# A change to a kernel

A Trainium2 kernel in Tile for eight cores. Each change is traced through the code before it is run; then its result is given, and at the end why.

## The inputs

From the reference program:

~~~python
D_MODEL = 2048
BATCH = 1
SEQ = 256
DEPTH = 2
N_META = 16
EPS = 1e-6
ATT_HEADS = 8
QK_NOPE = 128
QK_ROPE = 64
V_DIM = 128
Q_LORA = 512
KV_LORA = 256
ROPE_THETA = 10000.0
Q_BLOCK = 128
ATT_WIDTH = ATT_HEADS * V_DIM
SSM_GROUP = 16
SSM_WIDTH = D_MODEL - ATT_WIDTH
SSM_GROUPS = SSM_WIDTH // SSM_GROUP
SSM_STATE = 64
DT_MIN = 1e-3
DT_MAX = 1e-1
MIX_WIDTH = ATT_WIDTH + SSM_WIDTH
IN_COLS = Q_LORA + KV_LORA + QK_ROPE + SSM_WIDTH
D_FF = 5632
N_EXPERTS = 8
TOP_K = 2
D_FF_EXPERT = 1408
N_DENSE = (DEPTH + 1) // 2
N_MOE = DEPTH // 2
kernel_name = "hybrid_mla_s5_moe_encoder"
F32 = jnp.float32
~~~

The reference program's inputs, by name, type and shape, before any split over the cores:

~~~text
x: bfloat16 [1, 256, 2048]
meta_tokens: bfloat16 [16, 2048]
mix_norm: bfloat16 [2, 2048]
w_in: bfloat16 [2, 2048, 1856]
q_norm: bfloat16 [2, 512]
w_uq: bfloat16 [2, 512, 1536]
kv_norm: bfloat16 [2, 256]
w_ukv: bfloat16 [2, 256, 2048]
ssm_lambda_re: bfloat16 [2, 2, 64, 64]
ssm_lambda_im: bfloat16 [2, 2, 64, 64]
ssm_log_step: bfloat16 [2, 2, 64]
ssm_b_re: bfloat16 [2, 2, 64, 64, 16]
ssm_b_im: bfloat16 [2, 2, 64, 64, 16]
ssm_c_re: bfloat16 [2, 2, 64, 16, 64]
ssm_c_im: bfloat16 [2, 2, 64, 16, 64]
ssm_d: bfloat16 [2, 1024]
ssm_w_glu: bfloat16 [2, 1024, 1024]
attn_out_norm: bfloat16 [2, 1024]
ssm_out_norm: bfloat16 [2, 1024]
w_out: bfloat16 [2, 2048, 2048]
ffn_norm: bfloat16 [2, 2048]
dense_w_gate: bfloat16 [1, 2048, 5632]
dense_w_up: bfloat16 [1, 2048, 5632]
dense_w_down: bfloat16 [1, 5632, 2048]
moe_router: bfloat16 [1, 2048, 8]
moe_w_gate: bfloat16 [1, 8, 2048, 1408]
moe_w_up: bfloat16 [1, 8, 2048, 1408]
moe_w_down: bfloat16 [1, 8, 1408, 2048]
final_norm: bfloat16 [2048]
~~~

## The kernel

This version passes the check below. Parts that the changes do not touch are left out, as marked.

~~~python
import math
import numpy as np
from concourse import mybir
import concourse.bass as bass
F16 = mybir.dt.float16
BF = mybir.dt.bfloat16
F32 = mybir.dt.float32
U16 = mybir.dt.uint16
ALU = mybir.AluOpType
AF = mybir.ActivationFunctionType
AX = mybir.AxisListType
L = 272
META = 16
EPS = 1e-6
G8 = [list(range(8))]
R1, R2, R3, S, P = 0, 45056, 90112, 114688, 136960
MAGIC = 12582912.0
TWO_PI = 6.283185
def input_shard_spec():
    c8 = ("core_a", "core_b", "hbm")
    return {
        "w_uq": (None, None, c8),
# ... lines 23 to 43 left out
def _rope_consts():
    inv = 10000.0 ** (-np.arange(0, 64, 2, dtype=np.float64) / 64)
    ang = inv[:, None] * np.arange(L, dtype=np.float64)[None, :]
    c, s = np.cos(ang), np.sin(ang)
    cs = np.concatenate([c, c, s, s], 0)
    cd = np.concatenate([c, c, c, c], 0)
    sd = np.concatenate([s, s, s, s], 0)
    return cs, cd, sd
def kernel(tc, ins, outs):
    nc = tc.nc
    out = outs[0]
    V, A, PE, GP, SP = nc.vector, nc.scalar, nc.tensor, nc.gpsimd, nc.sync
# ... lines 56 to 62 left out
    NT = np.stack([nE, nE, nF, nF]).reshape(1, -1).repeat(128, 0)
    NM = np.stack([nE, nF]).reshape(1, -1).repeat(128, 0)
# ... lines 65 to 70 left out
    c4 = np.concatenate([(kk_[:, None] < kk_[None, :]).astype(np.float16), np.ones((128, 128), np.float16), np.tile(kk_[None, :].astype(np.float16), (128, 1))], 1)
    d_c4 = nc.inline_tensor(c4, name="k_c4")
    d_c3 = nc.inline_tensor(c3, name="k_c3")
    d_c1 = nc.inline_tensor(c1, name="k_c1")
    d_c2 = nc.inline_tensor(c2, name="k_c2")
    rows = np.arange(832)
# ... lines 77 to 85 left out
        for dup in range(2):
            sel[40 + j, dup * 64 + j] = 1
    for j in range(32):
        for dup in range(2):
# ... lines 90 to 92 left out
    with tc.manual_schedule(engines={mybir.EngineType.SP, mybir.EngineType.PE, mybir.EngineType.DVE, mybir.EngineType.Activation, mybir.EngineType.Pool}), tc.sbuf_pool(name="main", bufs=1) as pool, tc.psum_pool(name="ps", bufs=8) as pp:
        cnt = [0]
        def T(off, shape, dt, name):
            cnt[0] += 1
            return pool.tile(list(shape), dt, offset=off, name=f"{name}_{cnt[0]}", tag=f"{name}_{cnt[0]}")
        def PS():
            cnt[0] += 1
            return pp.tile([128, 512], F32, name="ps", tag="ps")
        def mm(o, l, r, st, sp):
            PE.matmul(o, lhsT=l, rhs=r, start=st, stop=sp)
        def warm(n):
            if not n:
                return
            wps = PS()
            for _ in range(n):
                mm(wps[:, :], I16[:], I16[:].unsqueeze(1).to_broadcast([128, 4, 128]), True, True)
        def xchg(dst, src, repeat=None, rearrange=None):
            with tc.collective(replica_groups=G8, shared_outs=[dst], sems=1) as cc:
                (recv,) = cc.sems
                inc = cc.remote_dma_broadcast_einops(dst.bitcast(U16), src.bitcast(U16), remote_sem=recv, repeat=repeat, rearrange=rearrange)
                cc.wait_inc(recv, inc, acquire=[dst])
        gdump = nc.dram_tensor("gdump", [16, 4], F16, kind="Internal")
        gcnt = [0]
        def gate(t):
            g = gcnt[0]
            gcnt[0] += 1
            SP.dma_start(out=gdump[g:g + 1, 0:2], in_=t)
        pof = [P + 57184]
        def small(shape, dt, name):
            n = int(np.prod(shape[1:])) * (4 if dt == F32 else 2)
            t = T(pof[0], shape, dt, name)
            pof[0] += (n + 31) // 32 * 32
            assert pof[0] <= 196608 - 512
            return t
        C2 = small([128, 4 + 64 + 32 + 35 + 10], F32, "c2")
        C1 = T(P, [128, 400], F32, "c1")
        SP.dma_start(out=C1[:], in_=d_c1[:, :])
        lamt = T(R3 + 14336, [32, 2, 2, 64], BF, "lamt")
        ldt = small([128, 32], BF, "ldt")
        gm0 = small([128, 16], F32, "gm0")
        gb = T(R3 + 14592, [16, 128], BF, "gb")
        XS = R2 + 28672
        xt = [T(XS + 4096 * j, [128, 2048], BF, "xt") for j in range(3)]
        SP.dma_start(out=xt[0][0:16, :], in_=ins["meta_tokens"][:, :])
        SP.dma_start(out=xt[0][16:128, :], in_=ins["x"][0, 0:112, :])
        SP.dma_start(out=xt[1][:, :], in_=ins["x"][0, 112:240, :])
        SP.dma_start(out=xt[2][0:16, :], in_=ins["x"][0, 240:256, :])
        xq = T(R3 + 23040, [128, 256], BF, "xq")
        SP.dma_start(out=xq[:], in_=ins["x"][0, 240:256, :].rearrange("t (c f) -> (t c) f", c=8))
        for i, nm in enumerate(("ssm_lambda_re", "ssm_lambda_im")):
            for dup in range(2):
                A.dma_start(out=lamt[:, i, dup, :], in_=ins[nm].rearrange("l d g p -> (l d g) p"))
        A.dma_start(out=C2[:], in_=d_c2[:, :])
        A.dma_start(out=ldt[:], in_=ins["ssm_log_step"].rearrange("l d g -> (l d g)").unsqueeze(0).to_broadcast([128, 32]))
        A.dma_start(out=gb[:], in_=ins["mix_norm"][0].rearrange("(k p) -> k p", p=128))
        PH = C2[:, 0:4]
        NT4 = C2[:, 4:68].rearrange("p (tj d) -> p tj d", d=2)
        NM2 = C2[:, 68:100].rearrange("p (tj d) -> p tj d", d=2)
        RJ = C2[:, 100:135]
        SGN = C2[:, 135:136]
        HPI = C2[:, 136:137]
        MHALF = C2[:, 137:145]
        ident = C1[:, 0:128]
        CS = C1[:, 128:400]
        C3 = T(P + 1600, [128, 544], F32, "c3")
        COSD, SIND = C3[:, 0:272], C3[:, 272:544]
# ... lines 159 to 161 left out
        I16 = T(P + 4288, [128, 128], F16, "i16")
        IBF = T(P + 4544, [128, 128], BF, "ibf")
        V.tensor_copy(IBF[:], ident)
        V.tensor_copy(I16[:], ident)
        H = T(P + 4800, [128, 2, L], F32, "h")
        smw = {}
        def load_win(l, part):
            w = smw.setdefault(l, {})
            if part == 0:
                w["win"] = T(S, [128, 16, 232], BF, "win")
            wi = ins["w_in"][l].rearrange("(k p) f -> p k f", p=128)
            for h in range(2):
                ks = slice(8 * h, 8 * h + 8)
                if part == 0:
                    SP.dma_start(out=w["win"][:, ks, 0:104], in_=wi[:, ks, bass.ds(pid * 104, 104)])
                else:
                    SP.dma_start(out=w["win"][:, ks, 104:232], in_=wi[:, ks, bass.ds(pid * 128 + 832, 128)])
        def load_small(l):
            w = smw.setdefault(l, {})
            w["wq"] = T(S + 17664, [128, 5, 256], BF, "wq")
            w["wkv"] = T(S + 20224, [128, 4, 256], BF, "wkv")
            GP.memset(w["wq"][:, 4, :], 0.0)
            GP.memset(w["wkv"][:, 0, :], 0.0)
            GP.memset(w["wkv"][:, 3, :], 0.0)
            q = ins["w_uq"][l]
            SP.dma_start(out=w["wq"][0:104, 0:4, 0:192], in_=q[0:416, :].rearrange("(s p) f -> p s f", p=104))
            SP.dma_start(out=w["wq"][0:96, 4, 0:192], in_=q[416:512, :])
            kv = ins["w_ukv"][l]
            SP.dma_start(out=w["wkv"][96:104, 0, :], in_=kv[0:8, :])
            SP.dma_start(out=w["wkv"][0:104, 1:3, :], in_=kv[8:216, :].rearrange("(s p) f -> p s f", p=104))
            SP.dma_start(out=w["wkv"][0:40, 3, :], in_=kv[216:256, :])
        def load_glu(l):
            w = smw[l]
            w["wglu"] = T(S + 15616, [128, 8, 128], BF, "wglu")
            SP.dma_start(out=w["wglu"][:], in_=ins["ssm_w_glu"][l].rearrange("(k p) f -> p k f", p=128))
            w["wout"] = T(S + 7424, [128, 16, 256], BF, "wout")
            for h in range(4):
                SP.dma_start(out=w["wout"][:, 4 * h:4 * h + 4, :], in_=ins["w_out"][l, 512 * h:512 * h + 512].rearrange("(k p) f -> p k f", p=128))
        rawt = [None] * 4
        def load_raw(i):
            nm = ("ssm_b_re", "ssm_b_im", "ssm_c_re", "ssm_c_im")[i]
            off = P + 36832 + 4096 * i if i < 2 else R3 + 14848 + 4096 * (i - 2)
            if i < 2:
                t = T(off, [32, 2, 1024], BF, "raw")
                for dup in range(2):
                    SP.dma_start(out=t[:, dup, :], in_=ins[nm].rearrange("l d g a b -> (l d g) (a b)"))
            else:
                t = T(off, [32, 16, 2, 64], BF, "raw")
                for dup in range(2):
                    SP.dma_start(out=t[:, :, dup, :], in_=ins[nm].rearrange("l d g a b -> (l d g) a b"))
            rawt[i] = t
        gsc = nc.dram_tensor("gsc", [2, 832], BF, kind="Internal")
        onebb = T(P + 45728 + 1024, [2, 64], BF, "oneb")
        V.memset(onebb[:], 1.0)
        SP.dma_start(out=gsc[:, 0:512], in_=ins["q_norm"][:, :])
        SP.dma_start(out=gsc[:, 512:768], in_=ins["kv_norm"][:, :])
        SP.dma_start(out=gsc[:, 768:832], in_=onebb[:])
# ... lines 219 to 225 left out
        def load_w0(k0, k1):
            for k in range(k0, k1):
                ksl = slice(128 * k, 128 * k + 128)
                SP.dma_start(out=W0[k // 8][:, k % 8, 0:704], in_=ins["dense_w_gate"][0, ksl, :])
                SP.dma_start(out=W0[k // 8][:, k % 8, 768:1408], in_=ins["dense_w_up"][0, ksl, 0:640])
        def load_w0_tail():
            for h in range(2):
                SP.dma_start(out=W0[h][:, :, 704:768], in_=ins["dense_w_up"][0, 1024 * h:1024 * h + 1024, 640:704].rearrange("(k p) f -> p k f", p=128))
# ... lines 234 to 239 left out
        def load_prm():
            for l in range(2):
                SP.dma_start(out=prm_b[0:104, l, 0:1], in_=gsc[l, bass.ds(pid * 104, 104)].unsqueeze(1))
        def load_prm2():
            for l in range(2):
                SP.dma_start(out=prm_b[:, l, 1:2], in_=ins["attn_out_norm"][l].unsqueeze(1))
                SP.dma_start(out=prm_b[:, l, 2:3], in_=ins["ssm_out_norm"][l].unsqueeze(1))
                SP.dma_start(out=prm_b[:, l, 3:5], in_=ins["ffn_norm"][l].rearrange("(k p) -> p k", p=128))
                SP.dma_start(out=prm_b[:, l, 5:7], in_=ins["mix_norm"][l, bass.ds(pid * 256, 256)].rearrange("(k p) -> p k", p=128))
                SP.dma_start(out=dtT[:, l, :], in_=ins["ssm_d"][l].rearrange("(g c) -> c g", c=16))
        onec = small([128, 4], BF, "onec")
        GP.memset(onec[:, 0:1], 1.0 / 2048)
        GP.memset(onec[:, 1:2], 1.0 / 1024)
        xo = [T(R2 + 23040 + 512 * j, [128, 256], BF, "xo") for j in range(3)]
        selb = T(P + 50176, [104, 256], F16, "selb")
        self_ = T(P + 45728, [104, 256], F32, "self")
        e8 = small([128, 8], F32, "e8")
        SP.dma_start(out=mkf[0:104, :], in_=d_mk[bass.ds(pid * 104, 104), :])
        load_small(0)
        load_prm()
        SP.dma_start(out=C3[:], in_=d_c3[:, :])
        SP.dma_start(out=self_[:], in_=d_sel[:, :])
        load_w0(0, 4)
        def load_rest0():
            SP.dma_start(out=xo[0][0:16, :], in_=ins["meta_tokens"][:, bass.ds(pid * 256, 256)])
            SP.dma_start(out=xo[0][16:128, :], in_=ins["x"][0, 0:112, bass.ds(pid * 256, 256)])
            SP.dma_start(out=xo[1][:, :], in_=ins["x"][0, 112:240, bass.ds(pid * 256, 256)])
            SP.dma_start(out=xo[2][0:16, :], in_=ins["x"][0, 240:256, bass.ds(pid * 256, 256)])
            load_glu(0)
            SP.dma_start(out=wr[:], in_=ins["moe_router"][0, bass.ds(pid * 256, 256), :].rearrange("(k p) e -> p k e", p=128))
            SP.dma_start(out=e8[:], in_=d_e8[bass.ds(pid * 128, 128), :])
            load_prm2()
            load_w0(4, 16)
            load_w0_tail()
        lamT = small([128, 2, 32], F32, "lamT")
        RAW = T(R2 + 24576, [128, 4, 16, 32], F16, "RAW")
        dtv = small([128, 32], F32, "dtv")
        def ssm_lam():
            ps = PS()
            for i in range(2):
                mm(ps[:, 32 * i:32 * i + 32], lamt[:, i].rearrange("r a b -> r (a b)"), IBF[0:32, 0:32], True, True)
            mm(ps[:, 64:80], gb[:], IBF[0:16, 0:16], True, True)
            V.tensor_copy(lamT[:].rearrange("p a b -> p (a b)"), ps[:, 0:64])
            V.tensor_copy(gm0[:], ps[:, 64:80])
            A.activation(out=dtv[:], in_=ldt[:], func=AF.Exp)
        def ssm_raw(i):
            ps = PS()
            for c in range(16):
                if i < 2:
                    src = rawt[i][:].rearrange("r u (p c) -> r c (u p)", c=16)[:, c, :]
                else:
                    src = rawt[i][:, c].rearrange("r u p -> r (u p)")
                mm(ps[:, 32 * c:32 * c + 32], src, IBF[0:32, 0:32], True, True)
            A.copy(RAW[:, i].rearrange("p c r -> p (c r)"), ps[:])
        def build_ssm(l, B0, B):
            sl = slice(16 * l, 16 * l + 16)
            n = [0]
            def sm():
                n[0] += 64
                assert n[0] <= 1536
                return T(B0 + n[0] - 64, [128, 16], F32, "bs")
            def tt(o, a, b, op):
                V.tensor_tensor(out=o, in0=a, in1=b, op=op)
            def fl2(t):
                return t.rearrange("p a b -> p (a b)")
            ZA = B0 + 1536
# ... lines 306 to 310 left out
            def nfrac(o, a, t):
                V.tensor_scalar(out=t, in0=a, scalar1=MAGIC, scalar2=None, op0=ALU.add)
                V.scalar_tensor_tensor(out=o, in0=t, scalar=MAGIC, in1=a, op0=ALU.subtract, op1=ALU.subtract)
# ... lines 314 to 330 left out
            tt(t3[:], li, li, ALU.mult)
            tt(den[:], den[:], t3[:], ALU.add)
            V.reciprocal(out=den[:], in_=den[:])
            er, e8r = sm(), sm()
            sn, csn, ab = sm(), sm(), sm()
            V.scalar_tensor_tensor(out=ab[:], in0=fr[:], scalar=-1.0, in1=fr[:], op0=ALU.mult, op1=ALU.max)
            yield
            A.activation(out=er[:], in_=rdt[:], func=AF.Exp)
            A.activation(out=e8r[:], in_=rdt[:], func=AF.Exp, scale=8.0)
            A.activation(out=mag[:], in_=mag[:], func=AF.Exp)
            A.activation(out=trn[:], in_=tcy[:], func=AF.Sin, scale=-TWO_PI)
            A.activation(out=sn[:], in_=fr[:], func=AF.Sin, scale=TWO_PI)
            A.activation(out=csn[:], in_=ab[:], func=AF.Sin, scale=-TWO_PI, bias=HPI)
            yield
            COS = T(P + 15776, [128, 16, 35], F32, "COS")
            SIN = T(P + 18016, [128, 16, 35], F32, "SIN")
            D0 = T(P + 20256, [128, 16, 35], F32, "D0")
            rcy = COS
            RE = GP if l else V
            RE.tensor_tensor(out=rcy[:], in0=f8[:].unsqueeze(2).to_broadcast([128, 16, 35]), in1=RJ.unsqueeze(1).to_broadcast([128, 16, 35]), op=ALU.mult)
            if l:
                GP.tensor_scalar(out=SIN[:], in0=rcy[:], scalar1=MAGIC, scalar2=None, op0=ALU.add)
                GP.tensor_scalar(out=SIN[:], in0=SIN[:], scalar1=MAGIC, scalar2=None, op0=ALU.subtract)
                GP.tensor_tensor(out=rcy[:], in0=SIN[:], in1=rcy[:], op=ALU.subtract)
            else:
                nfrac(rcy[:], rcy[:], SIN[:])
            tt(tT[:].rearrange("p (e u) j g -> p e u (j g)", e=2), trn[:].rearrange("p (e u) m -> p e u m", e=2), mag[:].unsqueeze(2).to_broadcast([128, 2, 2, 128]), ALU.mult)
            GP.tensor_copy(D0[:], e8r[:].unsqueeze(2).to_broadcast([128, 16, 35]))
            GP.memset(D0[:, :, 0:1], 0.0)
            yield
            Bre, Bim, Cre, Cim = (RAW[:, i, :, sl] for i in range(4))
            sh = [128, 8, 16, 16]
            def pterm(o, ta, xa):
                tt(o, tT[:, ta].unsqueeze(2).to_broadcast(sh), xa.unsqueeze(1).to_broadcast(sh), ALU.mult)
            EG = T(ZA, [128, 8, 16, 16], F16, "EG")
            tmpb = T(ZA + 4096, [128, 8, 16, 16], F16, "tmpb")
            ET = T(P + 22496, [128, 16, 128], F16, "ET")
            Fm = T(P + 26592, [128, 8, 16, 16], F16, "Fm")
            F2 = T(P + 30688, [128, 128, 16], F16, "F2")
            M = T(P + 34784, [128, 8, 128], F16, "M")
            pterm(EG[:], 0, Bre)
            pterm(tmpb[:], 1, Bim)
            tt(EG[:], EG[:], tmpb[:], ALU.add)
            yield
            A.activation(out=SIN[:], in_=rcy[:], func=AF.Sin, scale=SGN)
            V.scalar_tensor_tensor(out=COS[:], in0=rcy[:], scalar=-1.0, in1=rcy[:], op0=ALU.mult, op1=ALU.max)
            A.activation(out=COS[:], in_=COS[:], func=AF.Sin, scale=-TWO_PI, bias=HPI)
            EGf = EG[:].rearrange("p s c g -> p (s c) g")
            for q in range(4):
                ps = PS()
                for j in range(4):
                    mm(ps[:, 128 * j:128 * j + 128], EGf[:, :, 4 * q + j], I16[:], True, True)
                A.copy(fl2(ET[:, 4 * q:4 * q + 4]), ps[:])
            B.update(COS=COS, SIN=SIN, D0=D0, ET=ET, M=M)
            yield
            SE = GP
            def st(o, a, b, op):
                SE.tensor_tensor(out=o, in0=a, in1=b, op=op)
            nr, ni, sre, sim = sm(), sm(), sm(), sm()
            st(nr[:], er[:], csn[:], ALU.mult)
            SE.tensor_scalar(out=nr[:], in0=nr[:], scalar1=-1.0, scalar2=None, op0=ALU.add)
            st(ni[:], er[:], sn[:], ALU.mult)
            st(sre[:], nr[:], lr, ALU.mult)
            st(t3[:], ni[:], li, ALU.mult)
            st(sre[:], sre[:], t3[:], ALU.add)
            st(sre[:], sre[:], den[:], ALU.mult)
            st(sim[:], ni[:], lr, ALU.mult)
            st(t3[:], nr[:], li, ALU.mult)
            st(sim[:], sim[:], t3[:], ALU.subtract)
            st(sim[:], sim[:], den[:], ALU.mult)
            c_a = T(B0 + 12288, [128, 16, 16], F16, "cre")
            c_b = T(B0 + 12800, [128, 16, 16], F16, "cim")
            x1 = T(B0 + 11264, [128, 16, 16], F32, "x1")
            x2 = T(B0 + 13312, [128, 16, 16], F32, "x2")
            bc = lambda a: a.unsqueeze(1).to_broadcast([128, 16, 16])
            st(x1[:], Cre, bc(sre[:]), ALU.mult)
            st(x2[:], Cim, bc(sim[:]), ALU.mult)
            st(c_a[:], x1[:], x2[:], ALU.subtract)
            st(x1[:], Cre, bc(sim[:]), ALU.mult)
            st(x2[:], Cim, bc(sre[:]), ALU.mult)
            st(c_b[:], x1[:], x2[:], ALU.add)
            yield
            GP.tensor_tensor(out=tmpb[:], in0=tT[:, 3].unsqueeze(2).to_broadcast(sh), in1=c_b[:].unsqueeze(1).to_broadcast(sh), op=ALU.mult)
            pterm(Fm[:], 2, c_a[:])
            tt(Fm[:], Fm[:], tmpb[:], ALU.add)
            yield
            Bst = T(B0 + 13312, [128, 16, 16], F16, "bst")
            V.tensor_copy(Bst[0:64], Bre[0:64])
            V.tensor_copy(Bst[64:128], Bim[64:128])
            Ff = Fm[:].rearrange("p s c g -> p (s c) g")
            Fl = Fm[:].rearrange("p s c g -> p (s c g)")
            F2l = F2[:].rearrange("p a g -> p (a g)")
            KC = T(ZA, [16, 8, 240], F16, "KC")
            td = T(B0 + 13824, [16, 8, 16], F32, "td")
            tt(td[:], ident[0:16, 0:16].unsqueeze(1).to_broadcast([16, 8, 16]), dtT[:, l, :].unsqueeze(2).to_broadcast([16, 8, 16]), ALU.mult)
            for q in range(4):
                ps = PS()
                for j in range(2):
                    g = 2 * q + j
                    o = ps[0:16, 240 * j:240 * j + 240]
                    PE.matmul(o[:, 112:240], lhsT=Bst[:, :, g], rhs=Ff[:, :, g], start=True, stop=False, skip_group_check=True)
                    PE.matmul(o[:, 0:128], lhsT=Bst[:, :, 8 + g], rhs=Ff[:, :, 8 + g], start=False, stop=True, skip_group_check=True)
                p2 = ps[0:16, 0:480].rearrange("p (j c) -> p j c", j=2)
                A.copy(KC[:, 2 * q:2 * q + 2, :], p2)
                V.tensor_tensor(out=KC[:, 2 * q:2 * q + 2, 112:128], in0=p2[:, :, 112:128], in1=td[:, 2 * q:2 * q + 2, :], op=ALU.add)
            for s in range(8):
                SP.dma_start(out=M[16 * s:16 * s + 16, :, :], in_=KC[:, :, (7 - s) * 16:(7 - s) * 16 + 128])
            yield
            for q in range(4):
                ps = PS()
                mm(ps[0:64, :], I16[:, 64:128], Fl[:, 512 * q:512 * q + 512], True, True)
                mm(ps[64:128, :], I16[:, 0:64], Fl[:, 512 * q:512 * q + 512], True, True)
                A.copy(F2l[:, 512 * q:512 * q + 512], ps[:])
            B.update(F=Ff, F2=F2)
            yield
        def rs_tok(ms_src, n, name):
            r = T(misc(n * 4), [128, n], F32, name)
            V.tensor_scalar(out=r[:], in0=ms_src, scalar1=EPS, scalar2=None, op0=ALU.add)
            GP.tensor_tensor(out=r[:], in0=r[:], in1=MHALF[:, 0:n], op=ALU.pow)
            return r
        mof = [0]
        def misc(nbytes):
            nb = (nbytes + 31) // 32 * 32
            if mof[0] + nb > 1024:
                mof[0] = 0
            o = P + 50688 + mof[0]
            mof[0] += nb
            return o
        def rows_of(dst, cols, tts, doff, scale=None):
            diag = T(doff, [128, len(tts), 128], F32, "diag")
            V.tensor_tensor(out=diag[:], in0=ident.unsqueeze(1).to_broadcast([128, len(tts), 128]), in1=cols.unsqueeze(2).to_broadcast([128, len(tts), 128]), op=ALU.mult)
            ps = PS()
            w = tts[-1][1] - tts[0][0]
            for j, (a, b) in enumerate(tts):
                a0 = a - tts[0][0]
                mm(ps[:, a0:a0 + b - a], ones[0:b - a, :], diag[0:b - a, j, 0:b - a], True, True)
            A.copy(dst, ps[:, 0:w])
            return ps
        def part_ss(sqs, col, tts, base):
            ps = PS()
            for j, (a, b) in enumerate(tts):
                for i, s in enumerate(sqs):
                    mm(ps[0:b - a, j:j + 1], s[:, a - base:b - base], col, i == 0, i == len(sqs) - 1)
            return ps
        T0 = [(0, 128), (128, 256), (256, 272)]
        T1 = [(16, 144), (144, 272)]
        warm(7)
        ssm_lam()
        B = {}
        bgen = build_ssm(0, R3, B)
        XT = T(P + 6976, [128, 16, L], BF, "xt0")
        win0 = smw[0]["win"]
        wg32 = T(R2 + 12288, [128, 16, 104], F32, "wg32")
        whi = T(R2 + 5312, [128, 16, 104], F16, "whi")
        wlo = T(R2 + 8640, [128, 16, 104], F16, "wlo")
        wu0 = T(R2 + 40960, [128, 16, 128], F16, "wu0")
        def xtr(k0, k1):
            for k in range(k0, k1):
                ps = PS()
                for j, (a, b) in enumerate(T0):
                    mm(ps[:, a:b], xt[j][0:b - a, 128 * k:128 * k + 128], IBF[0:b - a, 0:b - a], True, True)
                if k < 4 or k % 2 == 0:
                    V.tensor_copy(XT[:, k, :], ps[:, 0:L])
                else:
                    A.copy(XT[:, k, :], ps[:, 0:L])
        ss0 = small([128, 3], F32, "ss0")
        GP.memset(ss0[:], 0.0)
        junk = T(R2 + 18944, [128, 2048], BF, "junk")
        sq8 = T(R3 + 23552, [128, 1], F32, "sq8")
        sel8 = T(R3 + 23616, [128, 16], F32, "sel8")
        def ssq(j):
            a, b = T0[j]
            if j == 2:
                A.activation(out=junk[:, 0:256], in_=xq[:], func=AF.Square, scale=2048.0 ** -0.5, accum_out=sq8[:])
                return
            A.activation(out=junk[0:b - a, :], in_=xt[j][0:b - a, :], func=AF.Square, scale=2048.0 ** -0.5, accum_out=ss0[0:b - a, j:j + 1])
        def wfold(h):
            ks = slice(8 * h, 8 * h + 8)
            gbc = lambda n: gm0[:, ks].unsqueeze(2).to_broadcast([128, 8, n])
            E_ = V if h else GP
            E_.tensor_tensor(out=wg32[:, ks], in0=win0[:, ks, 0:104], in1=gbc(104), op=ALU.mult)
            A.copy(whi[:, ks], wg32[:, ks])
        def ufold(h):
            ks = slice(8 * h, 8 * h + 8)
            gbc = lambda n: gm0[:, ks].unsqueeze(2).to_broadcast([128, 8, n])
            GP.tensor_tensor(out=wu0[:, ks], in0=win0[:, ks, 104:232], in1=gbc(128), op=ALU.mult)
        def wfold2(h):
            ks = slice(8 * h, 8 * h + 8)
            V.tensor_tensor(out=wlo[:, ks], in0=wg32[:, ks], in1=whi[:, ks], op=ALU.subtract)
        ssq(0)
        ssq(1)
        ssq(2)
        V.tensor_reduce(out=sel8[:], in_=ident.rearrange("p (t c) -> p t c", c=8), axis=AX.X, op=ALU.add)
        xtr(0, 16)
        ps = PS()
        mm(ps[0:16, 0:1], sel8[:], sq8[:], True, True)
        V.tensor_copy(ss0[0:16, 2:3], ps[0:16, 0:1])
        wfold(0)
        rh0t = rs_tok(ss0[:], 3, "rh0")
        wfold(1)
        wfold2(0)
        wfold2(1)
        for i in range(4):
            ssm_raw(i)
        warm(3)
        ufold(0)
        ufold(1)
        def prep0():
            V.tensor_copy(mkb[0:104, :], mkf[0:104, :])
            V.tensor_copy(prm[:, :, 0:1], prm_b[:, :, 0:1])
        def own_h():
            for m in range(2):
                ps = PS()
                for j, (a, b) in enumerate(T0):
                    mm(ps[:, a:b], xo[j][0:b - a, 128 * m:128 * m + 128], IBF[0:b - a, 0:b - a], True, True)
                A.copy(H[:, m, :], ps[:, 0:L])
        def send_A(l, gcol, q0, tts, hsq):
            w = L - q0
            n3 = len(tts)
            mA = T(P + 56064, [128, 2 * w + 2 * n3], F16, "mA")
            if n3 == 3:
                GP.memset(mA[:, 2 * w:], 0.0)
            for g in range(2):
                V.tensor_scalar(out=mA[:, g * w:(g + 1) * w], in0=H[:, g, q0:L], scalar1=prm[:, l, gcol + g:gcol + g + 1], scalar2=None, op0=ALU.mult)
            A.activation(out=hsq[:], in_=H[:, :, q0:L], func=AF.Square)
            ps = part_ss([hsq[:, 0], hsq[:, 1]], onec[:, 0:1], tts, q0)
            mv = mA[:, 2 * w:].bitcast(F32)
            for j, (a, b) in enumerate(tts):
                V.tensor_copy(mv[0:b - a, j:j + 1], ps[0:b - a, j:j + 1])
            XG = T(P + 6976, [128, 8, 2 * w + 2 * n3], F16, "XG")
            xchg(XG[:], mA[:], repeat="R p f -> S p R f")
            warm(10)
            ms = T(misc(12), [128, n3], F32, "msA")
            V.tensor_reduce(out=ms[:], in_=XG[:, :, 2 * w:].bitcast(F32).rearrange("p r c -> p c r"), axis=AX.X, op=ALU.add)
            r = rs_tok(ms[:], n3, "rA")
            return XG, r
        def mixer(l, get_x, rh, B, TA, W, loads, hooks):
# ... lines 568 to 572 left out
            XO = P + 6976
            nh = 1 if l else 2
            CW = nh * L
# ... lines 576 to 612 left out
            CG = T(P + 36832, [128, 8, L + 12], F16, "CG") if l else T(R2 + 28672, [128, 8, CW + 12], F16, "CG")
# ... lines 614 to 618 left out
            def ssm():
# ... lines 620 to 632 left out
                U = T(TA + 2592, [128, 8, 34], F16, "U")
# ... lines 634 to 655 left out
                    V.tensor_tensor(out=tA[:], in0=p1[:, 0:L].rearrange("p (g k) -> p g k", g=8), in1=B["COS"][:, ds, 1:35], op=ALU.mult)
                    V.tensor_tensor(out=tB[:], in0=p2[:, 0:L].rearrange("p (g k) -> p g k", g=8), in1=B["SIN"][:, ds, 1:35], op=ALU.mult)
                    V.tensor_tensor(out=v[:, ds, 1:35], in0=tA[:], in1=tB[:], op=ALU.add)
                    V.tensor_tensor_scan(out=fl(Gs[:, ds]), data0=fl(B["D0"][:, ds]), data1=fl(v[:, ds]), initial=0.0, op0=ALU.mult, op1=ALU.add)
# ... lines 660 to 693 left out
                GG = T(P + 41376, [128, 8, nq], F16, "GG")
                xchg(GG[:], mG[:], repeat="R p f -> S p R f")
                loads(1, GG[0:1, 0, 0:2])
                yield (g2, GG)
            def att():
                V.tensor_scalar(out=W["wq"][0:104, :, 192:224], in0=W["wq"][0:104, :, 160:192], scalar1=-1.0, scalar2=None, op0=ALU.mult)
# ... lines 700 to 702 left out
                msc = T(misc(24), [128, 6], F32, "msc")
                V.tensor_reduce(out=msc[:], in_=CG[:, :, CW:].bitcast(F32).rearrange("p r c -> p c r"), axis=AX.X, op=ALU.add)
                rc = rs_tok(msc[:], 6, "rc")
                rkv = rc[:, 0:3]
                Rk = T(TA + 15840, [128, L], F32, "Rk")
                rows_of(Rk[:], rkv, T0, TA + 19104)
                yield
                qn = T(XO, [128, nq], F32, "qn")
                qr = T(XO + 1088, [128, nq], F32, "qr")
# ... lines 712 to 724 left out
                V.tensor_tensor(out=kn[:], in0=psk[:, 0:L], in1=Rk[:], op=ALU.mult)
                yield
                psq, psr = PS(), PS()
                for o, c0 in ((psr, 128), (psq, 0)):
# ... lines 729 to 731 left out
                V.tensor_tensor(out=qr[:], in0=psr[:, 0:nq], in1=CS[:, q0:L], op=ALU.mult)
                A.copy(qn[:], psq[:, 0:nq])
                sc = 192.0 ** -0.5
                srq = T(misc(12), [128, 3], F32, "srq")
                V.tensor_scalar(out=srq[:], in0=rc[:, 3:6], scalar1=sc, scalar2=None, op0=ALU.mult)
                Vv = T(XO + 4352, [128, 3, 128], F16, "Vv")
                psv = PS()
                for j, (a, b) in enumerate(T0):
                    for s in range(4):
                        mm(psv[0:b - a, 128 * j:128 * j + 128], CG[0:104, 4 + s, a:b], W["wkv"][0:104, s, 128:256], s == 0, s == 3)
                for j, (a, b) in enumerate(T0):
                    A.activation(out=Vv[0:b - a, j, :], in_=psv[0:b - a, 128 * j:128 * j + 128], func=AF.Copy, scale=rkv[0:b - a, j:j + 1])
                yield
                Pm = T(XO + 5120, [128, 3, L], F16, "Pm")
                PT = T(XO + 6752, [128, 3, nq], F16, "PT")
# ... lines 747 to 785 left out
                OG = T(P + 36832, [128, 8, nq + 2 * n3], F16, "OG")
                xchg(OG[:], mO[:], repeat="R p f -> S p R f")
                yield OG
            gs, ga = ssm(), att()
            next(gs)
            hk("postU")
            next(ga)
            hk("att0")
            next(ga)
            next(gs)
            next(ga)
            hk("att1")
            g2, GG = next(gs)
            next(ga)
            OG = next(ga)
            def glu():
# ... lines 802 to 804 left out
                th = T(TA + 22272, [128, nq], F32, "th")
                A.activation(out=th[:], in_=psg[:, 0:nq], func=AF.Tanh, scale=0.5)
                V.scalar_tensor_tensor(out=g2[:], in0=th[:], scalar=1.0, in1=g2[:], op0=ALU.add, op1=ALU.mult)
                mS = T(P + 52832, [128, nq + 2 * n3], F16, "mS")
                GP.memset(mS[:, nq:], 0.0)
# ... lines 810 to 816 left out
                SG = T(P + 45728, [128, 8, nq + 2 * n3], F16, "SG")
# ... lines 818 to 820 left out
            SG = glu()
            def omm(pw, buf, kb0, m):
                for k in range(8):
                    mm(pw[m][:, 0:nq], W["wout"][:, kb0 + k, 128 * m:128 * m + 128], buf[:, k, 0:nq], k == 0, k == 7)
            def orow(buf, ro):
                ms = T(misc(12), [128, n3], F32, "ms")
                V.tensor_reduce(out=ms[:], in_=buf[:, :, nq:].bitcast(F32).rearrange("p r c -> p c r"), axis=AX.X, op=ALU.add)
                r = rs_tok(ms[:], n3, "rs")
                R = T(ro, [128, nq], F32, "R")
                rows_of(R[:], r[:], tq, TA + 19104)
                return R
            def oadd(pw, R, m):
                t = T(TA + 3136 + 1088 * m, [128, nq], F32, "wo")
                V.tensor_tensor(out=t[:], in0=pw[m][:, 0:nq], in1=R[:], op=ALU.mult)
                V.tensor_tensor(out=H[:, m, q0:L], in0=H[:, m, q0:L], in1=t[:], op=ALU.add)
# ... lines 836 to 838 left out
            RO = orow(OG, TA + 16928)
# ... lines 840 to 843 left out
            RS = orow(SG, TA + 18016)
            oadd(pz, RS, 0)
            oadd(pz, RS, 1)
        def glu_hid(pg, pu, R, R05, n, hid_out, i, base, rows=128):
            a = T(base, [128, n], F32, "ga")
            b = T(base + 1088, [128, n], F32, "gb")
            t = T(base + 2176 + 1088 * (i % 2), [128, n], F32, "gt")
            V.tensor_tensor(out=a[0:rows], in0=pg, in1=R[0:rows], op=ALU.mult)
            V.tensor_tensor(out=b[0:rows], in0=pu, in1=R05[0:rows], op=ALU.mult)
            A.activation(out=t[0:rows], in_=a[0:rows], func=AF.Tanh, scale=0.5)
            V.scalar_tensor_tensor(out=t[0:rows], in0=t[0:rows], scalar=1.0, in1=a[0:rows], op0=ALU.add, op1=ALU.mult)
            V.tensor_tensor(out=hid_out, in0=t[0:rows], in1=b[0:rows], op=ALU.mult)
        def loads0(step, t):
            if step == 0:
                gate(t)
                load_rest0()
        def rows0():
            prep0()
            next(bgen)
            next(bgen)
        def postC0():
            next(bgen)
        def postU0():
            next(bgen)
            next(bgen)
        def att0():
            next(bgen)
        def att1():
            for _ in bgen:
                pass
            V.tensor_copy(prm[:, :, 1:8], prm_b[:, :, 1:8])
            own_h()
        mixer(0, lambda k: XT[:, k, :], lambda: rh0t[:], B, R2, smw[0], loads0, {"rows": rows0, "postC": postC0, "postU": postU0, "att0": att0, "att1": att1})
        hsq = T(R2 + 23360, [128, 2, L], BF, "hsq")
        XG, rA = send_A(0, 3, 0, T0, hsq)
        gate(XG[0:1, 0, 0:2])
        DD = T(R3, [128, 6, 2048], BF, "DD")
        for k in range(6):
            n = 128 if k < 5 else 64
            if n == 64:
                GP.memset(DD[64:128, k, :], 0.0)
            SP.dma_start(out=DD[0:n, k, :], in_=ins["dense_w_down"][0, 128 * k:128 * k + n, :])
        load_win(1, 0)
# ... lines 887 to 889 left out
        MG = [T(R2 + 22528 * i, [128, 8, 1408], BF, "MG") for i in range(2)]
        MU = [T(R1 + 22528 * i, [128, 8, 1408], BF, "MU") for i in range(2)]
        def load_moe(t, nm, k0, k1):
            for k in range(k0, k1):
                SP.dma_start(out=t[k // 8][:, k % 8, :], in_=ins[nm][0, 0, 128 * k:128 * k + 128, :])
        B1 = {}
        bgen = build_ssm(1, R2 + 28672, B1)
        RF = T(P + 49024, [128, L], F32, "RF")
# ... lines 898 to 900 left out
        GP.memset(hid[64:128, 5, :], 0.0)
        next(bgen)
        next(bgen)
        wsel = lambda k: (W0[k // 8], k % 8)
        xk = lambda k: XG[:, k // 2, (k % 2) * L:(k % 2 + 1) * L]
        for f in range(5):
            pg, pu = PS(), PS()
            for o, w in ((pg, 0), (pu, 768)):
                for k in range(16):
                    t, kk = wsel(k)
                    mm(o[:, 0:L], t[:, kk, w + 128 * f:w + 128 * f + 128], xk(k), k == 0, k == 15)
            glu_hid(pg[:, 0:L], pu[:, 0:L], RF, RF, L, hid[:, f, :], f, P + 51712)
            if f < 4:
                next(bgen)
            if f == 2:
                next(bgen)
        pg = PS()
        for k in range(16):
            t, kk = wsel(k)
            mm(pg[:, 0:L], t[:, kk, 640:768], xk(k), k == 0, k == 15)
        glu_hid(pg[0:64, 0:L], pg[64:128, 0:L], RF, RF, L, hid[0:64, 5, :], 5, P + 51712, rows=64)
        src = [T(P + 6976 + 4352 * g, [128, 8, L], F16, "a2s") for g in range(2)]
        dst = [T(P + 36832 + 4352 * g, [128, 8, L], F16, "a2d") for g in range(2)]
# ... lines 924 to 942 left out
        NQ = 256
# ... lines 944 to 947 left out
        def loads1(step, t):
            gate(t)
            if step == 0:
                load_moe(MU, "moe_w_up", 0, 16)
# ... lines 952 to 955 left out
        SP.dma_start(out=C4[:], in_=d_c4[:, :])
        TRI, ON16, IOTA = C4[:, 0:128], C4[:, 128:256], C4[:, 256:384]
        V.tensor_tensor(out=wrg[:], in0=wr[:], in1=prm[:, 1, 3:5].unsqueeze(2).to_broadcast([128, 2, 8]), op=ALU.mult)
# ... lines 959 to 962 left out
        A.activation(out=hsq[:], in_=H[:, :, META:L], func=AF.Square)
# ... lines 964 to 987 left out
        def Q(shape, dt, name):
            n = int(np.prod(shape[1:])) * (2 if dt in (F16, BF) else 4)
            t = T(qo[0], shape, dt, name)
            qo[0] += (n + 31) // 32 * 32
            assert qo[0] <= P + 28640
            return t
        lgm = Q([128, 2, 9], F32, "lgm")
        V.tensor_reduce(out=lgm[:].rearrange("p j c -> p (j c)"), in_=XT2[:, :, 512:548].bitcast(F32).rearrange("p r c -> p c r"), axis=AX.X, op=ALU.add)
        rr = rs_tok(lgm[:, :, 8], 2, "rr")
        lg = Q([128, 2, 8], F32, "lg")
        V.tensor_tensor(out=lg[:], in0=lgm[:, :, 0:8], in1=rr[:].unsqueeze(2).to_broadcast([128, 2, 8]), op=ALU.mult)
# ... lines 999 to 1002 left out
        V.tensor_tensor(out=lo8[:], in0=lg[:], in1=e8[:].unsqueeze(1).to_broadcast([128, 2, 8]), op=ALU.mult)
        lo = Q([128, 2], F32, "lo")
        V.tensor_reduce(out=lo[:], in_=lo8[:], axis=AX.X, op=ALU.add)
        mask = Q([128, 2], F32, "mask")
        V.tensor_tensor(out=mask[:], in0=lo[:], in1=m8[:, :, 1], op=ALU.is_ge)
# ... lines 1008 to 1016 left out
        V.tensor_tensor(out=mr[:], in0=mask[:], in1=rr[:], op=ALU.mult)
        pos = Q([128, 4], F32, "pos")
        V.tensor_copy(pos[:, 0:3], psp[:, 0:3])
        ST = T(P + 19872, [128, 2, 128], F16, "ST")
        SG_ = T(P + 20896, [128, 2, 128], F16, "SGt")
        S2 = T(P + 20384, [128, 2, 128], F16, "S2")
        XA = T(P + 45728, [128, 16, 128], F16, "XA")
        hid = T(P + 24576, [128, 11, 128], F16, "hid1")
        Y = T(P + 15776, [128, 2048], F16, "Y")
# ... lines 1026 to 1031 left out
        ga = Q([128, 2, 2], F32, "ga")
        V.tensor_tensor(out=ga[:, :, 0], in0=m8[:, :, 1], in1=m8[:, :, 0], op=ALU.subtract)
        V.tensor_tensor(out=ga[:, :, 1], in0=lo[:], in1=m8[:, :, 0], op=ALU.subtract)
        A.activation(out=ga[:], in_=ga[:], func=AF.Exp)
        go = Q([128, 2], F32, "go")
        V.tensor_scalar(out=go[:], in0=ga[:, :, 0], scalar1=2.0, scalar2=2.0, op0=ALU.mult, op1=ALU.add)
        V.reciprocal(out=go[:], in_=go[:])
        V.tensor_tensor(out=go[:], in0=go[:], in1=ga[:, :, 1], op=ALU.mult)
        V.tensor_tensor(out=go[:], in0=go[:], in1=mask[:], op=ALU.mult)
        def moe_gather():
            for q in range(4):
                ps = PS()
                for i in range(4):
                    k = 4 * q + i
                    for j in range(2):
                        mm(ps[:, 128 * i:128 * i + 128], XT2[:, k // 2, 256 * j + 128 * (k % 2):256 * j + 128 * (k % 2) + 128], ST[:, j, :], j == 0, j == 1)
                o = XA[:, 4 * q:4 * q + 4, :].rearrange("p a b -> p (a b)")
                if q % 2 == 0:
                    V.tensor_copy(o, ps[:])
                else:
                    A.copy(o, ps[:])
        def moe_s2():
            for j in range(2):
                V.tensor_scalar(out=SG_[:, j, :], in0=IOTA, scalar1=pos[:, j:j + 1], scalar2=go[:, j:j + 1], op0=ALU.is_equal, op1=ALU.mult)
            ps = PS()
            for j in range(2):
                mm(ps[:, 128 * j:128 * j + 128], SG_[:, j, :], I16[:], True, True)
            A.copy(S2[:].rearrange("p j t -> p (j t)"), ps[:, 0:256])
# ... lines 1060 to 1108 left out
        SP.dma_start(out=gfb[:], in_=ins["final_norm"].rearrange("(k p) -> p k", p=128))
# ... lines 1110 to 1112 left out
        V.tensor_tensor(out=hf[:], in0=pf[:].rearrange("p (m t) -> p m t", m=16), in1=gf[:].unsqueeze(2).to_broadcast([128, 16, 32]), op=ALU.mult)
        sqf = T(P + 17984, [128, 16, 32], BF, "sqf")
        A.activation(out=sqf[:].rearrange("p m t -> p (m t)"), in_=pf[:], func=AF.Square)
# ... lines 1116 to 1127 left out
        V.tensor_scalar(out=mF[:], in0=pso[:], scalar1=rf[:, 0:1], scalar2=None, op0=ALU.mult)
        FG = T(P + 6976, [128, 8, 512], BF, "FG")
# ... lines 1130 to 1134 left out
~~~

## The check

Each version is built for the chip and then run in the instruction-level simulator with its race detector on. The run must end, and the outputs must be finite and agree with the reference within bounds. A version can fail by a data race, a semaphore race, a deadlock, NaN or inf, wrong values, a read of memory that it has not written, or a refusal by the build. The simulator fills memory that was never written with NaN and refuses most reads of bytes that still belong to an earlier tile. Tile gives a tile its slot at its first write; tiles of one tag take their slots in the order in which the code first writes them, while other ready work may be reordered; a deadlock over slots is found when the kernel is built. The race detector takes semaphore waits and drains, with what follows from them, as order. Queue order serves between TensorE's matmuls and transposes, except in the row-tile case below; on another engine it does not order a compute instruction's write after an earlier compute instruction's read, whatever the distance. It also counts as data races, when nothing orders them, two engines on one PSUM bank and 32-partition quadrant, reads included; two matmuls from different row tiles of one tiling mode into one bank and quadrant; and two Pool instructions in which different Q7 cores both read or both write the same 16 partitions, the cores being counted from each operand's start partition. A wait on an engine's compute instruction covers its earlier compute instructions. Most reads of SBUF or PSUM bytes last written under another tensor's name are refused, padding included.

## Change 1, to the kernel above

~~~diff
--- before.py
+++ after.py
@@ -126,25 +126,25 @@
             return t
         C2 = small([128, 4 + 64 + 32 + 35 + 10], F32, "c2")
         C1 = T(P, [128, 400], F32, "c1")
-        SP.dma_start(out=C1[:], in_=d_c1[:, :])
+        SP.dma_start(out=C1[:, 0:128], in_=d_c1[:, 0:128])
         lamt = T(R3 + 14336, [32, 2, 2, 64], BF, "lamt")
         ldt = small([128, 32], BF, "ldt")
         gm0 = small([128, 16], F32, "gm0")
-        gb = T(R3 + 14592, [16, 128], BF, "gb")
+        gb = T(R3 + 23680, [16, 128], BF, "gb")
         XS = R2 + 28672
         xt = [T(XS + 4096 * j, [128, 2048], BF, "xt") for j in range(3)]
         SP.dma_start(out=xt[0][0:16, :], in_=ins["meta_tokens"][:, :])
         SP.dma_start(out=xt[0][16:128, :], in_=ins["x"][0, 0:112, :])
         SP.dma_start(out=xt[1][:, :], in_=ins["x"][0, 112:240, :])
         SP.dma_start(out=xt[2][0:16, :], in_=ins["x"][0, 240:256, :])
+        SP.dma_start(out=gb[:], in_=ins["mix_norm"][0].rearrange("(k p) -> k p", p=128))
         xq = T(R3 + 23040, [128, 256], BF, "xq")
         SP.dma_start(out=xq[:], in_=ins["x"][0, 240:256, :].rearrange("t (c f) -> (t c) f", c=8))
+        GP.dma_start(out=C2[:], in_=d_c2[:, :])
         for i, nm in enumerate(("ssm_lambda_re", "ssm_lambda_im")):
             for dup in range(2):
-                A.dma_start(out=lamt[:, i, dup, :], in_=ins[nm].rearrange("l d g p -> (l d g) p"))
-        A.dma_start(out=C2[:], in_=d_c2[:, :])
-        A.dma_start(out=ldt[:], in_=ins["ssm_log_step"].rearrange("l d g -> (l d g)").unsqueeze(0).to_broadcast([128, 32]))
-        A.dma_start(out=gb[:], in_=ins["mix_norm"][0].rearrange("(k p) -> k p", p=128))
+                GP.dma_start(out=lamt[:, i, dup, :], in_=ins[nm].rearrange("l d g p -> (l d g) p"))
+        GP.dma_start(out=ldt[:], in_=ins["ssm_log_step"].rearrange("l d g -> (l d g)").unsqueeze(0).to_broadcast([128, 32]))
         PH = C2[:, 0:4]
         NT4 = C2[:, 4:68].rearrange("p (tj d) -> p tj d", d=2)
         NM2 = C2[:, 68:100].rearrange("p (tj d) -> p tj d", d=2)
@@ -258,6 +258,7 @@
         load_small(0)
         load_prm()
         SP.dma_start(out=C3[:], in_=d_c3[:, :])
+        SP.dma_start(out=C1[:, 128:400], in_=d_c1[:, 128:400])
         SP.dma_start(out=self_[:], in_=d_sel[:, :])
         load_w0(0, 4)
         def load_rest0():
@@ -341,7 +342,6 @@
             A.activation(out=trn[:], in_=tcy[:], func=AF.Sin, scale=-TWO_PI)
             A.activation(out=sn[:], in_=fr[:], func=AF.Sin, scale=TWO_PI)
             A.activation(out=csn[:], in_=ab[:], func=AF.Sin, scale=-TWO_PI, bias=HPI)
-            yield
             COS = T(P + 15776, [128, 16, 35], F32, "COS")
             SIN = T(P + 18016, [128, 16, 35], F32, "SIN")
             D0 = T(P + 20256, [128, 16, 35], F32, "D0")
@@ -354,35 +354,15 @@
                 GP.tensor_tensor(out=rcy[:], in0=SIN[:], in1=rcy[:], op=ALU.subtract)
             else:
                 nfrac(rcy[:], rcy[:], SIN[:])
+            yield
             tt(tT[:].rearrange("p (e u) j g -> p e u (j g)", e=2), trn[:].rearrange("p (e u) m -> p e u m", e=2), mag[:].unsqueeze(2).to_broadcast([128, 2, 2, 128]), ALU.mult)
+            A.activation(out=SIN[:], in_=rcy[:], func=AF.Sin, scale=SGN)
+            V.scalar_tensor_tensor(out=COS[:], in0=rcy[:], scalar=-1.0, in1=rcy[:], op0=ALU.mult, op1=ALU.max)
+            A.activation(out=COS[:], in_=COS[:], func=AF.Sin, scale=-TWO_PI, bias=HPI)
             GP.tensor_copy(D0[:], e8r[:].unsqueeze(2).to_broadcast([128, 16, 35]))
             GP.memset(D0[:, :, 0:1], 0.0)
             yield
             Bre, Bim, Cre, Cim = (RAW[:, i, :, sl] for i in range(4))
-            sh = [128, 8, 16, 16]
-            def pterm(o, ta, xa):
-                tt(o, tT[:, ta].unsqueeze(2).to_broadcast(sh), xa.unsqueeze(1).to_broadcast(sh), ALU.mult)
-            EG = T(ZA, [128, 8, 16, 16], F16, "EG")
-            tmpb = T(ZA + 4096, [128, 8, 16, 16], F16, "tmpb")
-            ET = T(P + 22496, [128, 16, 128], F16, "ET")
-            Fm = T(P + 26592, [128, 8, 16, 16], F16, "Fm")
-            F2 = T(P + 30688, [128, 128, 16], F16, "F2")
-            M = T(P + 34784, [128, 8, 128], F16, "M")
-            pterm(EG[:], 0, Bre)
-            pterm(tmpb[:], 1, Bim)
-            tt(EG[:], EG[:], tmpb[:], ALU.add)
-            yield
-            A.activation(out=SIN[:], in_=rcy[:], func=AF.Sin, scale=SGN)
-            V.scalar_tensor_tensor(out=COS[:], in0=rcy[:], scalar=-1.0, in1=rcy[:], op0=ALU.mult, op1=ALU.max)
-            A.activation(out=COS[:], in_=COS[:], func=AF.Sin, scale=-TWO_PI, bias=HPI)
-            EGf = EG[:].rearrange("p s c g -> p (s c) g")
-            for q in range(4):
-                ps = PS()
-                for j in range(4):
-                    mm(ps[:, 128 * j:128 * j + 128], EGf[:, :, 4 * q + j], I16[:], True, True)
-                A.copy(fl2(ET[:, 4 * q:4 * q + 4]), ps[:])
-            B.update(COS=COS, SIN=SIN, D0=D0, ET=ET, M=M)
-            yield
             SE = GP
             def st(o, a, b, op):
                 SE.tensor_tensor(out=o, in0=a, in1=b, op=op)
@@ -398,6 +378,7 @@
             st(t3[:], nr[:], li, ALU.mult)
             st(sim[:], sim[:], t3[:], ALU.subtract)
             st(sim[:], sim[:], den[:], ALU.mult)
+            yield
             c_a = T(B0 + 12288, [128, 16, 16], F16, "cre")
             c_b = T(B0 + 12800, [128, 16, 16], F16, "cim")
             x1 = T(B0 + 11264, [128, 16, 16], F32, "x1")
@@ -409,6 +390,27 @@
             st(x1[:], Cre, bc(sim[:]), ALU.mult)
             st(x2[:], Cim, bc(sre[:]), ALU.mult)
             st(c_b[:], x1[:], x2[:], ALU.add)
+            yield
+            sh = [128, 8, 16, 16]
+            def pterm(o, ta, xa):
+                tt(o, tT[:, ta].unsqueeze(2).to_broadcast(sh), xa.unsqueeze(1).to_broadcast(sh), ALU.mult)
+            EG = T(ZA, [128, 8, 16, 16], F16, "EG")
+            tmpb = T(ZA + 4096, [128, 8, 16, 16], F16, "tmpb")
+            ET = T(P + 22496, [128, 16, 128], F16, "ET")
+            Fm = T(P + 26592, [128, 8, 16, 16], F16, "Fm")
+            F2 = T(P + 30688, [128, 128, 16], F16, "F2")
+            M = T(P + 34784, [128, 8, 128], F16, "M")
+            pterm(EG[:], 0, Bre)
+            pterm(tmpb[:], 1, Bim)
+            tt(EG[:], EG[:], tmpb[:], ALU.add)
+            yield
+            EGf = EG[:].rearrange("p s c g -> p (s c) g")
+            for q in range(4):
+                ps = PS()
+                for j in range(4):
+                    mm(ps[:, 128 * j:128 * j + 128], EGf[:, :, 4 * q + j], I16[:], True, True)
+                A.copy(fl2(ET[:, 4 * q:4 * q + 4]), ps[:])
+            B.update(COS=COS, SIN=SIN, D0=D0, ET=ET, M=M)
             yield
             GP.tensor_tensor(out=tmpb[:], in0=tT[:, 3].unsqueeze(2).to_broadcast(sh), in1=c_b[:].unsqueeze(1).to_broadcast(sh), op=ALU.mult)
             pterm(Fm[:], 2, c_a[:])
@@ -431,9 +433,21 @@
                     PE.matmul(o[:, 112:240], lhsT=Bst[:, :, g], rhs=Ff[:, :, g], start=True, stop=False, skip_group_check=True)
                     PE.matmul(o[:, 0:128], lhsT=Bst[:, :, 8 + g], rhs=Ff[:, :, 8 + g], start=False, stop=True, skip_group_check=True)
                 p2 = ps[0:16, 0:480].rearrange("p (j c) -> p j c", j=2)
-                A.copy(KC[:, 2 * q:2 * q + 2, :], p2)
+                if q % 2 == 0 or l:
+                    A.copy(KC[:, 2 * q:2 * q + 2, :], p2)
+                else:
+                    V.tensor_copy(KC[:, 2 * q:2 * q + 2, :], p2)
                 V.tensor_tensor(out=KC[:, 2 * q:2 * q + 2, 112:128], in0=p2[:, :, 112:128], in1=td[:, 2 * q:2 * q + 2, :], op=ALU.add)
-            for s in range(8):
+            if l == 0:
+                Z16 = T(B0 + 14336, [16, 240], F16, "z16")
+                GP.memset(Z16[:], 0.0)
+                GP.tensor_copy(Z16[:, 112:128], I16[0:16, 0:16])
+                for q in range(4):
+                    ps = PS()
+                    for s in range(8):
+                        mm(ps[:, 0:256].rearrange("p (j c) -> p j c", j=2), Z16[:, 112 - 16 * s:240 - 16 * s], KC[:, 2 * q:2 * q + 2, (7 - s) * 16:(7 - s) * 16 + 128], s == 0, s == 7)
+                    V.tensor_copy(fl2(M[:, 2 * q:2 * q + 2]), ps[:, 0:256])
+            for s in range(8 if l else 0):
                 SP.dma_start(out=M[16 * s:16 * s + 16, :, :], in_=KC[:, :, (7 - s) * 16:(7 - s) * 16 + 128])
             yield
             for q in range(4):
@@ -474,10 +488,11 @@
             return ps
         T0 = [(0, 128), (128, 256), (256, 272)]
         T1 = [(16, 144), (144, 272)]
-        warm(7)
+        warm(12)
         ssm_lam()
         B = {}
         bgen = build_ssm(0, R3, B)
+        next(bgen)
         XT = T(P + 6976, [128, 16, L], BF, "xt0")
         win0 = smw[0]["win"]
         wg32 = T(R2 + 12288, [128, 16, 104], F32, "wg32")
@@ -507,8 +522,7 @@
         def wfold(h):
             ks = slice(8 * h, 8 * h + 8)
             gbc = lambda n: gm0[:, ks].unsqueeze(2).to_broadcast([128, 8, n])
-            E_ = V if h else GP
-            E_.tensor_tensor(out=wg32[:, ks], in0=win0[:, ks, 0:104], in1=gbc(104), op=ALU.mult)
+            GP.tensor_tensor(out=wg32[:, ks], in0=win0[:, ks, 0:104], in1=gbc(104), op=ALU.mult)
             A.copy(whi[:, ks], wg32[:, ks])
         def ufold(h):
             ks = slice(8 * h, 8 * h + 8)
@@ -530,9 +544,6 @@
         wfold(1)
         wfold2(0)
         wfold2(1)
-        for i in range(4):
-            ssm_raw(i)
-        warm(3)
         ufold(0)
         ufold(1)
         def prep0():
@@ -704,6 +715,7 @@
                 V.tensor_reduce(out=msc[:], in_=CG[:, :, CW:].bitcast(F32).rearrange("p r c -> p c r"), axis=AX.X, op=ALU.add)
                 rc = rs_tok(msc[:], 6, "rc")
                 rkv = rc[:, 0:3]
+                yield
                 Rk = T(TA + 15840, [128, L], F32, "Rk")
                 rows_of(Rk[:], rkv, T0, TA + 19104)
                 yield
@@ -734,6 +746,7 @@
                 sc = 192.0 ** -0.5
                 srq = T(misc(12), [128, 3], F32, "srq")
                 V.tensor_scalar(out=srq[:], in0=rc[:, 3:6], scalar1=sc, scalar2=None, op0=ALU.mult)
+                yield
                 Vv = T(XO + 4352, [128, 3, 128], F16, "Vv")
                 psv = PS()
                 for j, (a, b) in enumerate(T0):
@@ -792,7 +805,14 @@
             next(ga)
             hk("att0")
             next(ga)
-            next(gs)
+            next(ga)
+            hk("att1a")
+            if l:
+                next(gs)
+                next(ga)
+            else:
+                next(ga)
+                next(gs)
             next(ga)
             hk("att1")
             g2, GG = next(gs)
@@ -860,20 +880,23 @@
         def rows0():
             prep0()
             next(bgen)
-            next(bgen)
         def postC0():
             next(bgen)
+            next(bgen)
         def postU0():
+            for i in range(4):
+                ssm_raw(i)
+        def nx():
             next(bgen)
+        def nx2():
             next(bgen)
-        def att0():
             next(bgen)
         def att1():
             for _ in bgen:
                 pass
             V.tensor_copy(prm[:, :, 1:8], prm_b[:, :, 1:8])
             own_h()
-        mixer(0, lambda k: XT[:, k, :], lambda: rh0t[:], B, R2, smw[0], loads0, {"rows": rows0, "postC": postC0, "postU": postU0, "att0": att0, "att1": att1})
+        mixer(0, lambda k: XT[:, k, :], lambda: rh0t[:], B, R2, smw[0], loads0, {"rows": rows0, "postC": postC0, "postU": postU0, "att0": nx2, "att1a": nx, "att1": att1})
         hsq = T(R2 + 23360, [128, 2, L], BF, "hsq")
         XG, rA = send_A(0, 3, 0, T0, hsq)
         gate(XG[0:1, 0, 0:2])
@@ -910,9 +933,8 @@
                     t, kk = wsel(k)
                     mm(o[:, 0:L], t[:, kk, w + 128 * f:w + 128 * f + 128], xk(k), k == 0, k == 15)
             glu_hid(pg[:, 0:L], pu[:, 0:L], RF, RF, L, hid[:, f, :], f, P + 51712)
-            if f < 4:
-                next(bgen)
-            if f == 2:
+            next(bgen)
+            if f == 1:
                 next(bgen)
         pg = PS()
         for k in range(16):
~~~

### Trace

1. The hunks in diff order.
   - The C1 load is split: columns 0:128 early, 128:400 after C3.
   - `gb` moves from R3+14592 to R3+23680, and its DMA moves to SP. The C2, `lamt` and `ldt` DMAs move from the Activation queue to Pool.
   - `build_ssm`: the yields are re-cut, SIN/COS come earlier, the SE chain and `c_a`/`c_b` come before EG and ET.
   - KC evacuation alternates A and V for l=0. M for l=0 is built by matmuls with a new `Z16` at B0+14336 instead of 8 SP DMAs.
   - `warm(12)` replaces `warm(7)`; one `next(bgen)` comes before `XT`; the multiply in `wfold` is all Pool; `ssm_raw` leaves the prologue.
   - `att` gains two yields; the mixer's call order changes and has a new hook "att1a".
   - The layer-0 hooks are rewritten, and the dense loop's `next(bgen)` pattern changes.

2. C1 split. `ident` is C1[:, 0:128] and is loaded by the first DMA. CS is C1[:, 128:400], first visibly read in `V.tensor_tensor(out=qr[:], ... in1=CS[:, q0:L]`, inside `att`. The second DMA comes before `load_w0(0, 4)`, well ahead of that. 128 + 272 = 400, so no column is missed.

3. `gb`. `lamt` is 2*2*64*2 = 512 B, R3+14336..14848. The old `gb` at 14592..14848 lay inside it, so its first write had to wait for the `lamt` matmuls, which precede the `gb` matmul in `ssm_lam`. The new place is 23680..23936. Neighbours: `xq` 23040..23552, `sq8` from 23552, `sel8` 23616..23680. R3 ends at 24576. All are disjoint, so the old wait simply vanishes.

4. DMAs on Pool. They are plain copies with no transpose, and the `ldt` source repeats by broadcast. The Trainium skill (DMA: Bandwidth & Descriptors) ties only the plain DMA transpose to SP/ACT and lets a source repeat. The destinations are SBUF. Readers (`ssm_lam`, PH, HPI, MHALF) come later in the code, and Tile makes their waits.

5. Generator stages, counted. n1 ends after `ab`. n2: Exp/Sin, rcy, nfrac. n3: tT, SIN, COS, D0. n4: SE chain to `sim`. n5: `c_a`, `c_b`. n6: EG. n7: ET and `B.update`. n8: Fm. n9: KC, M. n10: F2. That is ten yields against nine before.
   Layer 0: n1 before `XT`; rows0 gives n2; postC gives n3, n4; postU runs `ssm_raw(0..3)`; att0 = nx2 gives n5, n6; att1a gives n7; att1 drains n8 to n10.
   Is RAW read before it is written? n4 only forms the views `Bre, Bim, Cre, Cim`; the first read is `st(x1[:], Cre, ...)` in n5, after postU. In order.

6. Does `ssm` need a key of B before it exists? Formerly `B.update` ran in postU, after the first `next(gs)`, so that stage read no key. The second `next(gs)` followed ET; now it follows att1a, which holds n7. F, F2 and M are needed no earlier than the third `next(gs)`, since the old att1 built them just before it; att1 still precedes it. The keys and writes keep their order.

7. `att` stages. Yields now: rkv, Rk, kn, srq, Vv, one hidden, OG = 7 (5 before, matching the five old calls). New calls for l=0: ga1, att0, ga2, ga3, att1a, ga4, gs2, ga5, att1, gs3, ga6, `OG = next(ga)` = 7. For l=1: ga1, ga2, ga3, gs2, ga4, ga5, gs3, ga6, ga7 = 7. OG receives the yielded OG in both. `hk` is in left-out lines; layer 1's treatment of a missing hook name is not visible, and is not guessed at.

8. Layer-1 generator. Two nexts before the loop, five in it, one extra at f=1: 8, leaving n9 and n10. Before: 2+4+1 = 7 of 9, leaving two as well. Whatever lines 924 to 942 do, they meet the same two stages. COS for l=1 is now written before the loop at P+15776. XG is 8*550*2 = 8800 B from P+6976, ending exactly at P+15776. No overlap.

9. Longer lives. `rawt` 0/1 at P+36832..45024 and 2/3 at R3+14848..23040 now live to postU. The first later writers visible in those ranges are GG at P+41376 and OG at P+36832, both after postU. The build tiles at R3 end at td: 13824+512 = 14336. RAW at R2+24576..28672 starts later and lies between `xo` (ends R2+24576) and CG (starts R2+28672). Early n1 writes the `sm` tiles R3..R3+1536, where no printed tile lives. The hidden places of `mkf` and the layer-0 messages are not shown.

10. `Z16`: 480 B at R3+14336..14816, over the dead `lamt`, read only in `ssm_lam`; Tile waits on that read. td ends at 14336 and `rawt[2]` starts at 14848. Fully memset, then identity at 112:128; both Pool writes start at partition 0, so the Q7 cores agree.

11. M by matmul. s=0: lhsT columns 112:240, KC 112:240. s=3: lhsT 64:192, KC 64:192. s=7: lhsT 0:128, KC 0:128. All are within 240. Z16[k, 112-16s+m] is 1 only at m = 16s+k, so out[16s+k] = KC[k, ..., (7-s)*16 + c], which is what the DMAs wrote. `s == 0` starts and `s == 7` stops one group of 256 fp32 columns in one bank; no other group is open there. Could a zero weight meet NaN? Each KC half is written at 0:128 and 112:240, so all 240 columns are finite. One nonzero per row makes the fp32 sum exact, and F16 returns the same value. All 8 M columns are filled by q = 0..3.

12. Odd q: `V.tensor_copy` then V's add on columns 112:128. Both are one engine writing the same bytes and reading one bank; Tile orders a write after a write. One PSUM input each: the add's other input `td` is SBUF. For even q, A then V on the bank are serialized by Tile's bank tracking.

13. PSUM slots. The four new PS tiles in n9 are each written, copied and freed in turn, as the F2 ones are. `ssm_raw` in postU takes four tiles of the same kind where ET took four. The new `srq` yield comes after psq and psr are read in the printed lines; only psv follows. What `ssm` holds over its yields is left out. No printed chain makes PE wait on itself.

14. EG after the SE chain. EG and tmpb cover B0+1536..9728; `c_a`, `c_b`, x1, x2 lie at 11264..14336. trn and mag are last visibly read by the tT write in n3, before either. COS in place over rcy: A's SIN reads rcy first and V's write follows; Tile orders them. `wfold` on Pool repeats an operand mix already used for h=0, all in SBUF.

15. Weighing. No printed line breaks an order, a count or a value. The riskiest new access is the matmul build of M over `Z16`; it closes with `Z16[:, 112 - 16 * s:240 - 16 * s]` against `KC[..., (7 - s) * 16 ...]`. What remains is a hidden tile over the longer-lived `rawt` or the early n1 tiles, which could block the build. The forecast is that the version passes.

Verdict before the run: it passes the check (chance of passing: 84 in 100).

### Result

The version passed the check.

## Why change 1 passed

A near version deadlocked:

~~~text
concourse.bass_interp.DeadlockException: Deadlock detected!
Tile lamt_3_107 (needed by I-122, InstDMACopy from kernel.py::146) is waiting for a slot of tag 'lamt_3' (without tag= or offset=, a tile's tag is its name) of pool 'main' (bufs=1); live tiles on the bytes of that tag's free slots: gb_6_110.
If tiles on the same bytes must be live at the same time, give one of them other bytes, for example with offset= or a larger ring window.
Core 0, ins I-123, InstDMACopy from kernel.py::146 deadlocked waiting for instruction I-122, InstDMACopy from kernel.py::146 to start in instruction I-123
[cut]
~~~

From that version to this one:

~~~diff
--- before.py
+++ after.py
@@ -131,5 +131,5 @@
         ldt = small([128, 32], BF, "ldt")
         gm0 = small([128, 16], F32, "gm0")
-        gb = T(R3 + 14592, [16, 128], BF, "gb")
+        gb = T(R3 + 23680, [16, 128], BF, "gb")
         XS = R2 + 28672
         xt = [T(XS + 4096 * j, [128, 2048], BF, "xt") for j in range(3)]
~~~

The place most easily broken is the pair of tiles `lamt` and `gb`. `lamt` is `T(R3 + 14336, [32, 2, 2, 64], BF, "lamt")`, 512 bytes, so it covers R3+14336 to R3+14848. The old `gb` at R3+14592 lay inside that range.

After the change the `gb` DMA stands on SP before the loop that loads `lamt`. A tile takes its bytes at its first write, so with the old offset `gb` holds them first. Its only printed read is `mm(ps[:, 64:80], gb[:], ...)` in `ssm_lam`, after the two matmuls that read `lamt`, on PE, where `manual_schedule` keeps the written order. `lamt` then waits for a matmul queued behind its own readers. The near version's message reports that wait, while the order of the matmuls is read from the code: `lamt_3_107` waits for a slot and the live tile on its bytes is `gb_6_110`.

The line `gb = T(R3 + 23680, [16, 128], BF, "gb")` removes the overlap: 23680 to 23936, past `sel8`, which ends at 23680, and below the region's end at 24576. In the kernel before the change the overlap was harmless, because `lamt` was written first and its matmuls came before the one that reads `gb`; `gb` only had to wait. The deciding rule, slot at first write, comes from the check's text, and the message agrees with it.

The trace in hindsight. The forecast was right. Step 3 decided it: it recounted both ranges and found the new place of `gb` free. Its words "the old wait simply vanishes" are true of the kernel before the change, but it did not see that the reordered DMAs turn that wait into a deadlock if the offset stays.

One sentence is false: step 9 says that the build tiles at R3 end at td, but `Z16` runs on to R3+14816, as step 10 itself counts. Nothing turns on it, since `rawt[2]` starts at R3+14848. Steps 5, 7, 8, 11 and 13 recount correctly.

Steps 6, 7, 9 and 13 rest partly on left-out lines: the keys `ssm` reads, `hk` with a missing name, the places of `mkf` and the messages, and PSUM tiles held across yields. The pass settles these for this version, and for the simulator only; no chip run was made.

To carry over. When a change reorders the first writes of tiles at fixed, overlapping offsets, check which tile now takes the bytes first and whether its last reader is queued behind a reader of the tile that must wait.
